# A change to a kernel

A Trainium2 kernel in raw Bass. Each change is traced through the code before it is run; then its result is given, and at the end why.

## The inputs

From the reference program:

~~~python
D_MODEL = 1024
BATCH = 1
SEQ = 512
DEPTH = 2
CONV_WIDTH = 3
HEAD_DIM = 64
N_HEADS = D_MODEL // HEAD_DIM
N_KV_GROUPS = 4
HEADS_PER_GROUP = N_HEADS // N_KV_GROUPS
N_BRANCH = 3
N_KV_SLOTS = 2 * N_BRANCH
CMP_BLOCK = 32
CMP_STRIDE = 16
CMP_HIDDEN = 256
SLC_BLOCK = 64
N_SELECT = 16
WINDOW = 512
Q_BLOCK = 128
FORCE_BONUS = 1000.0
ROPE_THETA = 10000.0
N_GROUPS = 4
EXPERTS_PER_GROUP = 8
N_EXPERTS = N_GROUPS * EXPERTS_PER_GROUP
TOP_K_INNER = 2
D_EXPERT = D_MODEL // 2
DISPATCH_ROWS = 256
RMS_EPS = 1e-6
kernel_name = 'hybrid_shortconv_nsa_hmoe'
_drawn_inputs = setup_inputs
def setup_inputs(seed: int = 0) -> dict:
    key = jax.random.key(seed)
    ks = iter(jax.random.split(key, 32))
    f32 = jnp.float32
    def nrm(shape, scale):
        return jax.random.normal(next(ks), shape, f32) * scale
    d = D_MODEL
    n_a = DEPTH // 2
    n_b = DEPTH - n_a
    gd = N_KV_GROUPS * HEAD_DIM
    qd = N_HEADS * HEAD_DIM
    cin = CMP_BLOCK * HEAD_DIM
    return {
        'x': nrm((BATCH, SEQ, d), 1.0),
        'positions': jnp.tile(jnp.arange(SEQ, dtype=jnp.int32)[None, :], (BATCH, 1)),
        'norm_mix': 1.0 + nrm((DEPTH, d), 0.02),
        'norm_ffn': 1.0 + nrm((DEPTH, d), 0.02),
        'conv_w_in': nrm((n_a, d, 3 * d), d ** -0.5),
        'conv_w': nrm((n_a, CONV_WIDTH, d), CONV_WIDTH ** -0.5),
        'conv_w_out': nrm((n_a, d, d), d ** -0.5),
        'norm_kv': 1.0 + nrm((d,), 0.02),
        'w_kv': nrm((d, N_KV_SLOTS * gd), d ** -0.5),
        'cmp_pos_k': nrm((CMP_BLOCK, HEAD_DIM), 0.1),
        'cmp_w1_k': nrm((cin, CMP_HIDDEN), cin ** -0.5),
        'cmp_w2_k': nrm((CMP_HIDDEN, HEAD_DIM), CMP_HIDDEN ** -0.5),
        'cmp_pos_v': nrm((CMP_BLOCK, HEAD_DIM), 0.1),
        'cmp_w1_v': nrm((cin, CMP_HIDDEN), cin ** -0.5),
        'cmp_w2_v': nrm((CMP_HIDDEN, HEAD_DIM), CMP_HIDDEN ** -0.5),
        'attn_w_in': nrm((n_b, d, qd + N_BRANCH * N_HEADS), d ** -0.5),
        'attn_w_out': nrm((n_b, qd, d), qd ** -0.5),
        'router_group_w': nrm((DEPTH, d, N_GROUPS), d ** -0.5),
        'router_group_b': nrm((DEPTH, N_GROUPS), 0.01),
        'router_expert_w': nrm((DEPTH, d, N_EXPERTS), d ** -0.5),
        'router_expert_b': nrm((DEPTH, N_EXPERTS), 0.01),
        'expert_w_gate': nrm((DEPTH, N_EXPERTS, d, D_EXPERT), d ** -0.5),
        'expert_w_up': nrm((DEPTH, N_EXPERTS, d, D_EXPERT), d ** -0.5),
        'expert_w_down': nrm((DEPTH, N_EXPERTS, D_EXPERT, d), D_EXPERT ** -0.5),
        'norm_final': 1.0 + nrm((d,), 0.02),
    }
def setup_inputs(seed=0):
    import zlib
    import numpy as np
    out = dict(_drawn_inputs(seed))
    spreads = {}
    factors = {'norm_kv': 6.137,
     'cmp_pos_k': 6.974,
     'router_group_b': 24.514,
     'norm_final': 8.478,
     'cmp_pos_v': 6.065}
    for name, (base, spread) in spreads.items():
        noise = np.random.default_rng([zlib.crc32(name.encode()), seed]).standard_normal(out[name].shape)
        drawn = base * np.exp(spread * noise) if base else spread * noise
        out[name] = __import__('jax').numpy.asarray(drawn.astype(out[name].dtype))
    for name, factor in factors.items():
        out[name] = (out[name] * factor).astype(out[name].dtype)
    return out
~~~

## The kernel

This version passes the check below. Parts that the changes do not touch are left out, as marked.

~~~python
import math
from contextlib import ExitStack
import concourse.bass as bass
from concourse import mybir
ALU = mybir.AluOpType
ACT = mybir.ActivationFunctionType
AX = mybir.AxisListType
F32 = mybir.dt.float32
F32R = mybir.dt.float32r
BF16 = mybir.dt.bfloat16
I32 = mybir.dt.int32
U32 = mybir.dt.uint32
P = 128
S = 512
D = 1024
NT = S // P
NK = D // P
EPS = 1e-6
NEG = -1e30
HD = 64
NH = 16
NG = 4
HPG = NH // NG
NBR = 3
CMP = 32
STRIDE = 16
NCMP = (S - CMP) // STRIDE + 1
NBLK = 32
HID = 256
NJ = CMP // 2
SCALE = HD ** -0.5
# ... lines 32 to 37 left out
E = G * EPG
F = D // 2
KF = F // P
C = 64
N_OVF = 2 * S // C
ROWS = (E + N_OVF) * C
NPIECE = 6
# ... lines 45 to 48 left out
NL = G + E
PAIR = 2
GS = PAIR * C
HK = NK // 2
class Chain:
    def __init__(self, eng, sem, base=0):
        self.eng, self.sem, self.n, self.base = eng, sem, 0, base
    def step(self, ins):
        self.n += 1
        ins.then_inc(self.sem, 1)
        self.eng.wait_ge(self.sem, self.base + self.n)
class Mem:
    pass
def program(nc, a, out):
    with ExitStack() as ctx:
        m = Mem()
        m.a, m.out = a, out
        def sb(name, shape, dt=F32):
            return ctx.enter_context(nc.sbuf_tensor(name, shape, dt))
        def sem(name):
            return ctx.enter_context(nc.semaphore(name))
# ... lines 70 to 73 left out
        m.sem = stage_sem
        m.x = sb("x_res", [P, NT, D])
        m.raw = sb("raw", [P, NPIECE, PIECE])
        m.ident = sb("ident", [P, P])
        m.identb = sb("identb", [P, P], BF16)
        m.before = sb("before", [P, P], BF16)
        m.ones = sb("ones", [P, P], BF16)
        m.iota = sb("iota", [P, GS])
        m.ss = sb("ss", [P, 9])
        m.rstd = sb("rstd", [P, 5, NT])
        m.idx = sb("idx", [P, NT, 2], U32)
# ... lines 85 to 91 stand in the diff
        setup(nc, m)
        with ExitStack() as layer:
            m.rows_y = overlay(nc, "left", ("k0_rows", [P, NT, 2, D], F32))[0]
            moe_memory(nc, m, 0, layer)
            c = overlay(nc, "right", ("c_hT", [P, NK, S], F32), ("c_u", [P, 2, S + 2], F32), ("c_csb", [P, 2, S], F32),
                        ("c_y", [P, 2, S], F32), ("c_zero", [P, S], F32))
            m.xhi, m.xlo = rows_memory(nc, 0, layer)
            with ExitStack() as stage:
                r = Router(nc, m, 0, layer, stage)
                conv_mixer(nc, m, r, *c)
            experts(nc, m, 0, r)
# ... lines 103 to 115 stand in the diff
            experts(nc, m, 1, r)
        final_norm(nc, m)
def moe_memory(nc, m, L, ctx):
    m.load[L] = [m.sem(f"load{L}_{q}") for q in range(NR)]
    m.raw2 = ctx.enter_context(nc.sbuf_tensor(f"raw2_{L}", [P, NR - NPIECE, PIECE], F32))
    m.slot = ctx.enter_context(nc.sbuf_tensor(f"m{L}_slot", [P, NT, 2], F32))
def rows_memory(nc, L, ctx):
    return [ctx.enter_context(nc.sbuf_tensor(f"m{L}_{n}", [P, NT, NK, P], F32R, side="right")) for n in ("xhi", "xlo")]
def overlay(nc, side, *specs):
    with ExitStack() as ctx:
        return [ctx.enter_context(nc.sbuf_tensor(name, shape, dt, side=side)) for name, shape, dt in specs]
def flat(x):
    return x.rearrange("p a b c -> p (a b c)")
# ... lines 129 to 132 left out
def setup(nc, m):
    filled = m.sem("const_filled")
    m.x_in = [m.sem(f"x_in{t}") for t in range(NT)]
    with nc.Block() as block:
# ... lines 137 to 141 left out
        def _(pool):
            pool.memset(m.ident[:], 0.0).then_inc(filled, 1)
# ... lines 144 to 152 left out
            pool.tensor_copy(m.identb[:], m.ident[:]).then_inc(m.ready, 1)
            pool.wait_ge(m.ready, 1)
class Norm:
    def __init__(self, m, name, n):
        self.m, self.n = m, n
        self.sq, self.ms, self.rt = m.sem(name + "_squares"), m.sem(name + "_mean"), m.sem(name + "_root")
        self.own, self.xn = m.sem(name + "_own"), m.sem(name + "_normed")
        self.tr = m.sem(name + "_transposed")
        self.steps = None
    def scalar_tile(self, act, t, junk):
        m = self.m
        act.activation(junk, m.x[:, t, :], ACT.Square, accum_out=m.ss[:, t:t + 1]).then_inc(self.sq, 1)
# ... lines 165 to 172 left out
        self.steps = self.steps or Chain(dve, self.own)
        own, ms, rs, tmp = self.steps, m.ss[:, 4 + t:5 + t], m.rstd[:, self.n, t:t + 1], m.ss[:, 8:9]
# ... lines 175 to 183 left out
    def tensor(self, pe, xn):
        for t in range(NT):
            pe.wait_ge(self.xn, t + 1)
            for k in range(NK):
                tr = pe.transpose(self.m.ps[k][:, t * P:(t + 1) * P], xn[:, t, k::NK], self.m.ident[:])
                if t == NT - 1:
                    tr.then_inc(self.tr, 1)
# ... lines 191 to 193 left out
        self.own, self.added = m.sem(f"k{L}_own"), m.sem(f"k{L}_added")
# ... lines 195 to 221 left out
def conv_mixer(nc, m, r, hT, u, csb, y, zero):
# ... lines 223 to 225 left out
    with ExitStack() as ctx:
        def sb(name, shape, dt=F32):
            return ctx.enter_context(nc.sbuf_tensor(name, shape, dt))
# ... lines 229 to 244 left out
        def _(sp):
# ... lines 246 to 257 left out
            for rows in blank:
                for h in range(2):
                    sp.dma_start(rows[:, h * S:(h + 1) * S], zero[:]).then_inc(s_blank, 16)
# ... lines 261 to 266 left out
        def _(act):
# ... lines 268 to 271 left out
            for k in range(0, NK, 2):
                act.wait_ge(nrm.tr, k + 1)
                act.activation(hT[:, k, :], m.ps[k][:], ACT.Copy, scale=gain[:, k:k + 1]).then_inc(s_ev[0], 1)
            for j in range(NK):
# ... lines 276 to 278 left out
                act.activation(csb[:, j % 2, :], m.ps[3 * (j % 2)][:], ACT.Copy).then_inc(s_cc, 1)
# ... lines 280 to 285 left out
        def _(dve):
# ... lines 287 to 297 left out
            for k in range(1, NK, 2):
                dve.wait_ge(nrm.tr, k + 1)
# ... lines 300 to 316 left out
        def _(pe):
            nrm.tensor(pe, xn)
            for j in range(NK):
# ... lines 320 to 322 left out
                for i, c in enumerate((1, 2, 0)):
                    pe.wait_ge(s_win[n % 2][c], 16 * (n // 2 + 1))
                    for k in range(NK):
                        if j == 0 and i == 0:
                            pe.wait_ge(s_ev[k % 2], k // 2 + 1)
                        mm = pe.matmul(m.ps[3 * (j % 2) + i][:],
                                       win[:, n % 2, k, c, (j % 2) * P:(j % 2 + 1) * P], hT[:, k, :],
                                       start=(k == 0), stop=(k == NK - 1))
                    mm.then_inc(s_proj, 1)
# ... lines 332 to 334 left out
PIECES = (("expert_w_gate", 0), ("expert_w_up", 0), ("expert_w_gate", 1), ("expert_w_up", 1),
# ... lines 336 to 340 left out
    name, half = PIECES[p % NPIECE]
    rows = "e (h p k) n -> h e p (k n)" if name == "expert_w_down" else "e (p h k) n -> h e p (k n)"
# ... lines 343 to 350 left out
class Router:
    def __init__(self, nc, m, L, keep, tmp):
# ... lines 353 to 363 left out
        def sb(ctx, name, shape, dt=F32):
            side = "right" if ctx is keep else "left"
            return ctx.enter_context(nc.sbuf_tensor(f"r{L}_{name}", shape, dt, side=side))
        def sem(name):
            return m.sem(f"r{L}_{name}")
        self.xn, self.hT, self.gb = cut(NT, D), cut(2, NK, P), cut(D)
        self.wr, self.bias, self.lg = cut(NK, NL), cut(NL), cut(NL)
# ... lines 371 to 375 left out
        self.top = sb(keep, "top", [P, 2, NT])
        self.w = sb(keep, "w", [P, 4, NT])
        self.tab, self.tabf = sb(keep, "tab", [1, N_OVF, E]), sb(keep, "tabf", [1, N_OVF + 1])
        self.both = sb(tmp, "both", [P, NT, E], BF16)
        self.t4 = sb(tmp, "t4", [P, 2, G])
        self.c1 = sb(tmp, "c1", [P, 4])
        self.one, self.base = sb(tmp, "one", [P, E]), sb(tmp, "base", [P, 2, E])
# ... lines 383 to 386 left out
        self.s_tr, self.s_ev = sem("transposed"), [sem("hT_act"), sem("hT_dve")]
# ... lines 388 to 392 left out
    def sync_weights(self, sp):
        a, L = self.m.a, self.L
        sp.dma_start(self.gb, a["norm_ffn"][L:L + 1, :].broadcast_to([P, D])).then_inc(self.s_gb, 16)
        with self.nc.allow_non_contiguous_dma(reason="router weights are 1% of the bytes"):
            sp.dma_start(self.wr[:, :, 0:G], a["router_group_w"][L].rearrange("(p k) g -> p k g", k=NK)).then_inc(self.s_w, 16)
            sp.dma_start(self.wr[:, :, G:], a["router_expert_w"][L].rearrange("(p k) g -> p k g", k=NK)).then_inc(self.s_w, 16)
            sp.dma_start(self.bias[:, 0:G], a["router_group_b"][L:L + 1, :].broadcast_to([P, G])).then_inc(self.s_w, 16)
# ... lines 400 to 476 left out
    def low_parts(self, pool):
        for t in range(NT):
            pool.wait_ge(self.s_xhi, t + 1)
            pool.tensor_tensor(self.m.xlo[:, t], by_k(self.xn[:, t, :]), self.m.xhi[:, t].bitcast(F32),
                               ALU.subtract).then_inc(self.s_xlo, 1)
    def vector(self, dve):
        m = self.m
        own = Chain(dve, self.s_own)
# ... lines 485 to 575 left out
        own = Chain(dve, self.s_own2)
# ... lines 577 to 589 left out
def may_wait(eng, s, v):
    if not isinstance(v, int) or v > 0:
        eng.wait_ge(s, v)
def experts(nc, m, L, r):
    with ExitStack() as ctx:
        def sb(name, shape, dt=F32):
            return ctx.enter_context(nc.sbuf_tensor(f"e{L}_{name}", shape, dt))
        def sem(name):
            return m.sem(f"e{L}_{name}")
        pick = sb("pick", [P, 2, NT, GS], F32R)
        rows = sb("rows", [GS, 2, HK, P])
# ... lines 601 to 614 left out
        wait = may_wait
        def pe_gather(pe, n):
            q, h = n // 2, n % 2
            wait(pe, s_rev, n - 1)
            for t in range(NT):
                wait(pe, s_pick, NT * q + t + 1)
                for x in (m.xhi, m.xlo):
                    mm = pe.matmul(ps_r[h][:], pick[:, q % 2, t, :],
                                   x[:, t, h * HK:(h + 1) * HK, :].rearrange("p k q -> p (k q)"),
                                   start=(t == 0 and x is m.xhi), stop=(t == NT - 1 and x is m.xlo))
            mm.then_inc(s_rg, 1)
        def pe_turn(pe, n):
# ... lines 627 to 629 left out
            for k in range(HK):
                tr = pe.transpose(ps_t[h][:, k * GS:(k + 1) * GS], rows[:, h, k, :], m.ident[:])
            tr.then_inc(s_xt, 1)
        def pe_gate_up(pe, c):
            q, u = c // PAIR, c % PAIR
            wait(pe, s_hid, c)
            for b in range(2):
# ... lines 637 to 640 left out
                for kk in range(4):
                    k = 4 * b + kk
                    for i, p in enumerate(pieces):
                        mm = pe.matmul(ps_gu[C - C * i:2 * C - C * i, :], xT[:, q % 2, k, u * C:(u + 1) * C],
                                       ring(m, L, p)[:, kk * F:(kk + 1) * F], start=(k == 0), stop=(k == NK - 1))
                        if kk == 3:
                            mm.then_inc(s_used, 1)
        def pe_transpose(pe, c):
            wait(pe, s_hid, c + 1)
            wait(pe, s_hev, c)
            for i in range(KF):
                h, kk = i // 2, i % 2
                tr = pe.transpose(ps_h[:, i * C:(i + 1) * C], hid[:, h * (F // 2) + kk:(h + 1) * (F // 2):2],
                                  m.ident[0:C, 0:C])
            tr.then_inc(s_ht, 1)
        def pe_down(pe, c):
            wait(pe, s_hev, c + 1)
            wait(pe, s_yev, c - 1)
            for h in range(2):
                p = NPIECE * c + 4 + h
                wait(pe, load[p % NR], p // NR * 16 + 16)
                for kk in range(2):
                    for n in range(2):
                        mm = pe.matmul(ps_y[c % 2][n * C:(n + 1) * C, :], hT[:, 2 * h + kk, :],
                                       ring(m, L, p)[:, kk * D + n * 512:kk * D + (n + 1) * 512],
                                       start=(h == 0 and kk == 0), stop=(h == 1 and kk == 1))
                mm.then_inc(s_used, 1)
# ... lines 668 to 673 left out
        def act_rows(act, n):
            wait(act, s_rg, n + 1)
            wait(act, s_xt, n - 1)
            act.activation(rows[:, n % 2].rearrange("p k q -> p (k q)"), ps_r[n % 2][:], ACT.Copy).then_inc(s_rev, 1)
        def act_step(act, c):
# ... lines 679 to 684 left out
            act.activation(ysb[:, c % 2, :], ps_y[c % 2][:], ACT.Copy).then_inc(s_yev, 1)
# ... lines 686 to 714 left out
        def chunks(eng, step):
            for c in range(E):
                step(c)
            eng.wait_ge(r.s_table, 1)
# ... lines 719 to 727 left out
            def step(c):
                e = c
                if c >= E:
                    e = sp.value_load(m.ovf_e[0:1, c - E + 1:c - E + 2], min_val=0, max_val=E - 1)
                for p in range(NPIECE * c, NPIECE * (c + 1)):
                    if p >= NR:
                        sp.wait_ge(s_used, p - NR + 1)
                        load_piece(sp, m, L, p, e)
# ... lines 736 to 743 left out
        def _(pool):
            pool.wait_ge(r.s_table, 1)
            n = pool.value_load(m.novf[0:1, 0:1], min_val=0, max_val=N_OVF)
            for half in s_st:
                pool.wait_ge(half, E // 2 * 32)
# ... lines 749 to 798 left out
N_SHARED = 2
def shared_kv(nc, m, ctx):
    a = m.a
    NF = 4 + 4 + 8
    NB = NG * NCMP
    def keep(name, shape, dt=F32):
        return ctx.enter_context(nc.sbuf_tensor("a_" + name, shape, dt))
    m.q = keep("q", [P, NK, S])
    m.gates = keep("gates", [P, NT, NH, NBR])
    m.causal = keep("causal", [P, P], BF16)
    with ExitStack() as tmp:
        def sb(name, shape, dt=F32):
            return tmp.enter_context(nc.sbuf_tensor("b_" + name, shape, dt))
# ... lines 812 to 821 left out
        rope, posi = sb("rope", [P, 2, S]), sb("posi", [P, S], I32)
        raw, prod = sb("rawk", [P, 2, S]), sb("prod", [P, 2, 2, S])
        gtmp = sb("gtmp", [P, NT, NH * NBR])
        kc, vc = sb("kc", [P, NG, NBLK]), sb("vc", [P, NG, 2, 2 * HD])
        cmask, cmx, csm = sb("cmask", [P, NT, NBLK]), sb("cmx", [P, 2, NT * HPG]), sb("csm", [P, 2, NT * HPG])
        cvT, two = sb("cvT", [P, 2, 2, S]), sb("two", [P, NG, S])
        cv_flat, two_flat = cvT[:].rearrange("p a b s -> p (a b s)"), two[:].rearrange("p g s -> p (g s)")
        hid, t1 = (cv_flat[:, i * S:(i + 1) * S].rearrange("p (i n) -> p i n", i=2) for i in range(2))
        hT = cv_flat[:, 2 * S:2 * S + 4 * NB].rearrange("p (i k n) -> p i k n", i=2, k=2)
        pc = two_flat[:, 0:2 * S].rearrange("p (b n c) -> p b n c", b=2, c=NBLK)
        pcT = two_flat[:, 2 * S:4 * S].rearrange("p (b q) -> p b q", b=2)
        nrm, arrived = Norm(m, "b", 2), Combine(m, 0)
        FB, VB, SB, PB = (7, 0, 1), (3, 6), (3, 5), (2, 4)
        BANK_G, BANK_T = 4, 6
        HB = (5, 6)
# ... lines 837 to 841 left out
        s_two, s_blk, s_mask, s_zero = m.sem("b_two"), m.sem("b_blocks"), m.sem("b_masks"), m.sem("b_zeroed")
        s_gate, s_g, s_ge = m.sem("b_gate_products"), m.sem("b_gate"), m.sem("b_gate_exp")
        s_hid, s_hs, s_th, s_gelu = m.sem("z_hidden"), m.sem("z_hid_sb"), m.sem("z_tanh"), m.sem("z_gelu")
# ... lines 845 to 851 stand in the diff
            return w.rearrange("(p k) c -> p k c", k=NK)[:, :, c:c + n]
        def rotated_source(i):
            return m.q[:, i - 4, :] if i < 12 else raw[:, i % 2, :]
        block = tmp.enter_context(nc.Block())
        @block.sync
        def _(sp):
# ... lines 858 to 862 left out
            with nc.allow_non_contiguous_dma(reason="small vectors"):
# ... lines 864 to 867 left out
                sp.dma_start(posi[:], a["positions"].broadcast_to([P, S])).then_inc(s_pos, 16)
# ... lines 869 to 871 left out
                for i, c in enumerate("kv"):
                    sp.dma_start(w2[:, i], a[f"cmp_w2_{c}"].rearrange("(k p) n -> p k n", p=P)).then_inc(s_z, 16)
                    sp.dma_start(pos[:, i], a[f"cmp_pos_{c}"].rearrange("(j two) d -> (two d) j", two=2)
                                 ).then_inc(s_z, 16)
                sp.dma_start(wg[:], weight("attn_w_in", NH * HD, NH * NBR)).then_inc(s_wg, 16)
# ... lines 877 to 887 left out
        def _(pool):
            arrived.gathers(pool)
            pool.memset(vc[:], 0.0).then_inc(s_zero, 1)
            pool.memset(kc[:], 0.0).then_inc(s_zero, 1)
# ... lines 892 to 898 stand in the diff
                                   base=t * P - (CMP - 1), pattern=[[-STRIDE, NBLK]],
                                   channel_multiplier=1).then_inc(s_mask, 1)
        @block.scalar
        def _(act):
# ... lines 903 to 906 left out
            def turned(i, k):
                act.wait_ge(nrm.tr, k + 1)
                act.activation((hkv, hq)[i][:, k, :], m.ps[k][:], ACT.Copy, scale=gain[:, i, k:k + 1]
                               ).then_inc((s_kv, s_q)[i][0], 1)
            def compressed_source(i):
                act.wait_ge(s_feat, i + 1)
                act.activation(cvT[:, i // 2, i % 2, :], m.ps[FB[i % 3]][:], ACT.Copy).then_inc(s_raw, 1)
            def rotated(i):
                j, bank = i - 4, m.ps[FB[i % 3]]
# ... lines 916 to 918 left out
                act.activation(rotated_source(i), bank[:], ACT.Copy).then_inc(s_raw, 1)
# ... lines 920 to 925 left out
            def tanh(i):
                act.wait_ge(s_hs, i + 1)
                act.activation(t1[0:NB, i, :], t1[0:NB, i, :], ACT.Tanh, scale=(2 / PI) ** 0.5).then_inc(s_th, 1)
            def cmp_exp(g):
                act.wait_ge(s_cmx, g + 1)
                act.activation(pc[:, g % 2], pc[:, g % 2], ACT.Exp, scale=SCALE).then_inc(s_cex, 1)
            def cmp_transposed(g):
# ... lines 933 to 935 left out
                act.activation(pcT[:, g % 2, :], m.ps[BANK_T][:], ACT.Copy).then_inc(s_cT, 1)
            def cmp_out(g):
                act.wait_ge(s_cpv, g + 1)
                for pair in range(2):
                    act.activation(m.q[:, 2 * g + pair, :], m.ps[PB[pair]][:], ACT.Copy).then_inc(s_co, 1)
# ... lines 941 to 943 left out
            act.activation(rope[:, 0, :], ang[:, 1, :], ACT.Sin).then_inc(s_sin, 1)
            act.activation(rope[:, 1, :], ang[:, 0, :], ACT.Sin).then_inc(s_sin, 1)
# ... lines 946 to 950 left out
            act.activation(gtmp[:], gtmp[:], ACT.Exp, scale=-1.0).then_inc(s_ge, 1)
# ... lines 952 to 976 left out
        def _(dve):
# ... lines 978 to 980 left out
            for i in range(2):
                for k in range(4):
                    dve.wait_ge(nrm.tr, k + 1)
# ... lines 984 to 1004 left out
            def shift(kind):
# ... lines 1006 to 1008 left out
                for g in range(NG):
                    src = cvT[64 * (g % 2):64 * (g % 2) + 64, kind, g // 2, :]
                    dve.tensor_copy(two[0:64, g, :], src)
                    c = dve.tensor_copy(two[64:P, g, 0:S - 1], src[:, 1:S])
                c.then_inc(s_two, 1)
            def blocks(kind):
                dve.wait_ge(s_z, 64)
                dve.wait_ge(s_two, kind + 1)
                for j in range(NJ):
                    src = two[:, :, 2 * j:2 * j + (NCMP - 1) * STRIDE + 1:STRIDE]
                    c = dve.tensor_scalar(blk[:, kind, j], src, pos[:, kind, j:j + 1], None, ALU.add)
                c.then_inc(s_blk, 1)
            def rotate(i):
                j = i - 4
                cos_part, sin_part = prod[:, j % 2, 0, :], prod[:, j % 2, 1, :]
                dve.wait_ge(s_raw, i + 1)
                if j >= 2:
                    dve.wait_ge(s_rot, j - 1)
                if i == 12:
# ... lines 1028 to 1034 stand in the diff
                else:
                    br, g0 = (i - 12) // 2, 2 * (i % 2)
# ... lines 1037 to 1052 stand in the diff
                    dve.wait_ge(s_two, 2)
                h, t = hid[0:NB, i, :], t1[0:NB, i, :]
                own.step(dve.tensor_copy(h, m.ps[HB[i]][0:NB, 0:HID]))
                own.step(dve.tensor_tensor(t, h, h, ALU.mult))
                own.step(dve.tensor_scalar(t, t, 0.044715, 1.0, ALU.mult, ALU.add))
                dve.tensor_tensor(t, t, h, ALU.mult).then_inc(s_hs, 1)
            def gelu_outer(i):
                h, t = hid[0:NB, i, :], t1[0:NB, i, :]
# ... lines 1061 to 1063 left out
            def hidden_turned(i):
                dve.wait_ge(s_tr, i + 1)
                dve.tensor_copy(hT[:, i], m.ps[HB[i]][:, 0:2 * NB].rearrange("p (k n) -> p k n", k=2)).then_inc(s_hT, 1)
            def keys_done():
                dve.wait_ge(s_out, 1)
                dve.wait_ge(s_zero, 4)
                for to in range(2):
                    dve.tensor_copy(kc[64 * to:64 * to + 64, :, 0:NCMP],
                                    m.ps[SB[0]][0:64, 0:NB].rearrange("p (g c) -> p g c", g=NG)).then_inc(s_kc, 1)
            def values_done():
                dve.wait_ge(s_out, 2)
                for h in range(HPG):
                    dve.tensor_copy(vc[NBLK * h:NBLK * h + NCMP, :, h // 2, (h % 2) * HD:(h % 2 + 1) * HD],
                                    m.ps[PB[0]][0:NCMP, 0:NG * HD].rearrange("p (g d) -> p g d", g=NG)).then_inc(s_kc, 1)
            def per_head(x):
                return x.unsqueeze(2).broadcast_to([P, NT * HPG, NBLK])
            def cmp_shift(g):
# ... lines 1081 to 1087 left out
                by_tile = p.rearrange("p (t h) c -> p t h c", t=NT)
                for odd in range(2):
                    own.step(dve.tensor_tensor(
                        by_tile[:, :, odd::2, :],
                        m.ps[SB[odd]][:, 0:NT * 2 * NBLK].rearrange("p (t h c) -> p t h c", t=NT, h=2),
                        cmask[:].unsqueeze(2).broadcast_to([P, NT, 2, NBLK]), ALU.add))
                own.step(dve.tensor_reduce(mxs, p, AX.X, ALU.max))
                own.step(dve.tensor_scalar(mxs, mxs, 0.1 * NEG, None, ALU.max))
                dve.tensor_tensor(p, p, per_head(mxs), ALU.subtract).then_inc(s_cmx, 1)
            def cmp_scale(g):
# ... lines 1098 to 1116 stand in the diff
            signs()
            shift(1)
            blocks(1)
            rotate(4)
# ... lines 1121 to 1150 left out
        def _(pe):
            nrm.tensor(pe, xn)
            def feature(i):
# ... lines 1154 to 1163 left out
                for k in range(NK):
# ... lines 1165 to 1168 left out
                    mm = pe.matmul(m.ps[FB[i % 3]][:], wk[:, n % 2, k, (i % 2) * P:(i % 2 + 1) * P], h[:, k, :],
                                   start=(k == 0), stop=(k == NK - 1))
                mm.then_inc(s_feat, 1)
            def gate_products():
                pe.wait_ge(s_wg, 16)
                for t in range(NT):
                    for k in range(NK):
                        mm = pe.matmul(m.ps[BANK_G][:, t * NH * NBR:(t + 1) * NH * NBR], hq[:, k, t * P:(t + 1) * P],
                                       wg[:, k, :], start=(k == 0), stop=(k == NK - 1))
                mm.then_inc(s_gate, 1)
            def hidden(i):
                pe.wait_ge(s_w1[i], 16)
                pe.wait_ge(s_blk, i + 1)
                for j in range(NJ):
                    mm = pe.matmul(m.ps[HB[i]][0:NB, 0:HID], blk[:, i, j].rearrange("p g c -> p (g c)"), w1[i][:, j, :],
                                   start=(j == 0), stop=(j == NJ - 1))
                mm.then_inc(s_hid, 1)
            def hidden_turn(i):
                pe.wait_ge(s_gelu, i + 1)
                for k in range(2):
                    tr = pe.transpose(m.ps[HB[i]][:, k * NB:(k + 1) * NB], hid[0:NB, i, k * P:(k + 1) * P],
                                      m.ident[0:NB, 0:NB])
                tr.then_inc(s_tr, 1)
            def keys():
                pe.wait_ge(s_z, 64)
                pe.wait_ge(s_hT, 1)
                for k in range(2):
                    mm = pe.matmul(m.ps[SB[0]][0:64, 0:NB], w2[:, 0, k, :], hT[:, 0, k, :], start=(k == 0), stop=(k == 1))
                mm.then_inc(s_out, 1)
            def values_compressed():
                pe.wait_ge(s_hT, 2)
                for g in range(NG):
                    for k in range(2):
                        mm = pe.matmul(m.ps[PB[0]][0:NCMP, g * HD:(g + 1) * HD], hT[:, 1, k, g * NCMP:(g + 1) * NCMP],
                                       w2[:, 1, k, :], start=(k == 0), stop=(k == 1))
                mm.then_inc(s_out, 1)
            def cmp_scores(g):
# ... lines 1206 to 1210 left out
                for t in range(NT):
                    for h in range(HPG):
                        rows = slice(64 * (h % 2), 64 * (h % 2) + 64)
                        c = (2 * t + h // 2) * NBLK
                        mm = pe.matmul(m.ps[SB[h % 2]][:, c:c + NBLK], m.q[rows, 2 * g + h // 2, t * P:(t + 1) * P],
                                       kc[rows, g, :], start=True, stop=True)
                        if t == NT - 1 and h >= 2:
                            mm.then_inc(s_csc, 1)
            def cmp_turn(g):
# ... lines 1220 to 1224 left out
                for t in range(NT):
                    tr = pe.transpose(m.ps[BANK_T][:, t * P:(t + 1) * P],
                                      pc[:, g % 2, t * HPG:(t + 1) * HPG, :].rearrange("p h c -> p (h c)"), m.ident[:])
                tr.then_inc(s_ctr, 1)
            def cmp_product(g):
# ... lines 1230 to 1232 left out
                else:
                    pe.wait_ge(s_kc, 2 + HPG)
                    pe.wait_ge(s_g, 1)
                pe.wait_ge(s_cos, 2 * g + 2)
                for pair in range(2):
                    mm = pe.matmul(m.ps[PB[pair]][:], vc[:, g, pair, :], pcT[:, g % 2, :], start=True, stop=True)
                mm.then_inc(s_cpv, 1)
            def token_major(t):
                if t == 0:
                    pe.wait_ge(s_wv, 32)
                    pe.wait_ge(s_cmx, NG)
                    pe.wait_ge(s_cT, NG)
                if t >= 2:
                    pe.wait_ge(s_vev, t - 1)
                for k in range(NK):
                    mm = pe.matmul(m.ps[VB[t % 2]][:].rearrange("p (b c) -> p b c", b=2), hkv[:, k, t * P:(t + 1) * P],
                                   wv[:, :, k, :], start=(k == 0), stop=(k == NK - 1))
                mm.then_inc(s_tok, 1)
# ... lines 1251 to 1284 left out
def attention(nc, m, r):
    a = m.a
    with ExitStack() as ctx:
        def sb(name, shape, dt=F32):
# ... lines 1289 to 1310 stand in the diff
            sp.dma_start(wout[:], a["attn_w_out"][0].rearrange("(j p) n -> p j n", p=P)).then_inc(s_wo, 16)
            prefetch(sp, m, 1, (0, 1))
            sp.wait_ge(s_oT, len(steps) // N_SHARED)
            r.sync_weights(sp)
# ... lines 1315 to 1317 left out
        def _(pool):
            r.low_parts(pool)
        @block.tensor
        def _(pe):
            def scores(i, pair):
                t, g, b = steps[i]
                n = (t + 1) * P
                if i:
                    pe.wait_ge(s_ex, HPG * (i - 1) + 2 * pair + 2)
                for h in (2 * pair, 2 * pair + 1):
                    rows = slice(64 * (h % 2), 64 * (h % 2) + 64)
                    pe.matmul(m.ps[h][:, 0:n], m.qr[rows, (g * HPG + h) // 2, t * P:(t + 1) * P],
                              m.kT[rows, b, g, 0:n], start=True, stop=False)
                for h in (2 * pair, 2 * pair + 1):
                    pe.matmul(m.ps[h][:, t * P:n], m.identb[:], m.causal[:], start=False, stop=True).then_inc(s_sc, 1)
# ... lines 1333 to 1346 stand in the diff
                o = i // N_SHARED
# ... lines 1348 to 1359 stand in the diff
                for half in range(2):
                    if i < len(steps):
                        scores(i, half)
                    if 2 <= i < len(steps) + 2:
                        values(i - 2, half)
                    if i >= 3:
                        product(i - 3, half)
# ... lines 1367 to 1452 stand in the diff
_INS = ["x", "positions", "norm_mix", "norm_ffn", "conv_w_in", "conv_w", "conv_w_out", "norm_kv", "w_kv",
        "cmp_pos_k", "cmp_w1_k", "cmp_w2_k", "cmp_pos_v", "cmp_w1_v", "cmp_w2_v", "attn_w_in", "attn_w_out",
        "router_group_w", "router_group_b", "router_expert_w", "router_expert_b",
        "expert_w_gate", "expert_w_up", "expert_w_down", "norm_final"]
def kernel(**inputs):
# ... lines 1458 to 1462 left out
    half = HD // 2
    arrays["in_inv_freq"] = (np.float32(10000.0) ** (-np.arange(half, dtype=np.float32) / np.float32(half)))
    a = {name[3:]: nc.dram_tensor(name, v.shape, mybir.dt.from_np(v.dtype), kind="ExternalInput").ap()
         for name, v in arrays.items()}
    out = nc.dram_tensor("out_0", (1, S, D), F32, kind="ExternalOutput").ap()
# ... lines 1468 to 1470 left out
~~~

## The check

Each version is built for the chip and then run in the instruction-level simulator with its race detector on. The run must end, and the outputs must be finite and agree with the reference within bounds. A version can fail by a data race, a semaphore race, a deadlock, NaN or inf, wrong values, a read of memory that it has not written, or a refusal by the build. The simulator fills memory that was never written with NaN and refuses most reads of bytes that still belong to an earlier tile.

## Change 1, to the kernel above

~~~diff
--- before.py
+++ after.py
@@ -85,7 +85,8 @@
         m.wts = sb("wts", [P, NT, 2])
         m.novf = sb("novf", [1, 1], I32)
         m.ovf_e = sb("ovf_e", [1, N_OVF + 1], I32)
-        m.ps = [ctx.enter_context(nc.psum_tensor(f"ps{i}", [P, 512], F32)) for i in range(8)]
+        m.banks = ctx.enter_context(nc.psum_tensor("ps", [P, 8, 512], F32))
+        m.ps = [m.banks[:, i, :] for i in range(8)]
         m.slots_y = nc.dram_tensor("slots_y", (ROWS, D), F32, kind="Internal").ap()
         m.ready = sem("constants_ready")
         m.load = {}
@@ -103,13 +104,15 @@
         recycle_semaphores(nc, m)
         with ExitStack() as layer:
             m.kT, m.v, m.qr, m.spare = overlay(
-                nc, "left", ("a_kT", [P, 2, NG, S], F32), ("a_v", [P, NT, 2, NG, 2, HD], F32R),
+                nc, "left", ("a_kT", [P, 2, NG, S], F32), ("a_v", [P, 2, NT, 2, NG, HD], F32),
                 ("a_qr", [P, NK, S], F32), ("a_spare", [P, 4 * PIECE], F32))
             rows_y = overlay(nc, "left", ("k1_rows", [P, NT, 2, D], F32))[0]
             moe_memory(nc, m, 1, layer)
+            m.v = m.v[:, 0]
             with ExitStack() as stage:
                 shared_kv(nc, m, stage)
                 m.rows_y = rows_y
+                m.prT = overlay(nc, "right", ("t_prT", [P, 4, NT, S], F32))[0]
                 m.xhi, m.xlo = rows_memory(nc, 1, layer)
                 r = Router(nc, m, 1, layer, stage)
                 attention(nc, m, r)
@@ -845,7 +848,7 @@
         s_tr, s_hT, s_out, s_kc = m.sem("z_tr"), m.sem("z_hT"), m.sem("z_out"), m.sem("z_kc")
         s_csc, s_cmx, s_cex, s_cpn = (m.sem("t_cmp_" + n) for n in ("scores", "shifted", "exp", "scaled"))
         s_ctr, s_cT, s_cpv, s_co = (m.sem("t_cmp_" + n) for n in ("tr", "pT", "pv", "out"))
-        s_tok, s_cv, s_vev = m.sem("b_tokens"), m.sem("b_cv"), m.sem("b_v_evicted")
+        s_tok, s_vev = m.sem("b_tokens"), m.sem("b_v_evicted")
         cols = [("w_kv", 0), ("w_kv", 256)] + [("attn_w_in", 256 * i) for i in range(4)] + [("w_kv", 512), ("w_kv", 1024)]
         def weight(name, c, n):
             w = a[name] if name == "w_kv" else a[name][0]
@@ -892,7 +895,7 @@
             pool.memset(cmask[:], 0.0).then_inc(s_zero, 1)
             pool.memset(m.causal[:], 0.0).then_inc(s_zero, 1)
             pool.wait_ge(s_zero, 4)
-            pool.affine_select(out=m.causal[:], in_=m.causal[:], compare_op=ALU.is_ge, fill=NEG, base=0,
+            pool.affine_select(out=m.causal[:], in_=m.causal[:], compare_op=ALU.is_ge, fill=-NEG, base=0,
                                pattern=[[-1, P]], channel_multiplier=1).then_inc(s_mask, 1)
             for t in range(NT):
                 pool.affine_select(out=cmask[:, t, :], in_=cmask[:, t, :], compare_op=ALU.is_ge, fill=NEG,
@@ -1028,7 +1031,11 @@
                     dve.wait_ge(s_hid, 2)
                 dve.tensor_tensor(cos_part, rotated_source(i), rope[:, 0, :], ALU.mult).then_inc(s_cos, 1)
                 dve.wait_ge(s_swap, j + 1)
-                own.step(dve.tensor_tensor(sin_part, sin_part, rope[:, 1, :], ALU.mult))
+                if i < 12:
+                    own.step(dve.tensor_tensor(sin_part, sin_part, rope[:, 1, :], ALU.mult))
+                else:
+                    own.step(dve.scalar_tensor_tensor(out=sin_part, in0=sin_part, scalar=-SCALE, in1=rope[:, 1, :],
+                                                      op0=ALU.mult, op1=ALU.mult))
                 dve.wait_ge(s_cos, j + 1)
                 if i < 12:
                     r = dve.tensor_tensor(m.qr[:, i - 4, :], cos_part, sin_part, ALU.add)
@@ -1037,16 +1044,16 @@
                     for g in range(2):
                         rows = slice(64 * g, 64 * g + 64)
                         for to in range(2):
-                            r = dve.tensor_tensor(m.kT[64 * to:64 * to + 64, br, g0 + g, :], prod[rows, j % 2, 0, :],
-                                                  prod[rows, j % 2, 1, :], ALU.add)
+                            r = dve.scalar_tensor_tensor(
+                                out=m.kT[64 * to:64 * to + 64, br, g0 + g, :], in0=prod[rows, j % 2, 0, :], scalar=-SCALE,
+                                in1=prod[rows, j % 2, 1, :], op0=ALU.mult, op1=ALU.add)
                 r.then_inc(s_rot, 1)
             def gates_copy():
                 dve.wait_ge(s_gate, 1)
                 dve.tensor_copy(gtmp[:], m.ps[BANK_G][:, 0:NT * NH * NBR].rearrange("p (t n) -> p t n", t=NT)).then_inc(s_g, 1)
             def gates_done():
                 dve.wait_ge(s_ge, 1)
-                own.step(dve.tensor_scalar(gtmp[:], gtmp[:], 1.0, None, ALU.add))
-                own.step(dve.reciprocal(m.gates[:].rearrange("p t h b -> p t (h b)"), gtmp[:]))
+                own.step(dve.tensor_scalar(m.gates[:].rearrange("p t h b -> p t (h b)"), gtmp[:], 1.0, None, ALU.add))
             def gelu_inner(i):
                 dve.wait_ge(s_hid, i + 1)
                 if i == 0:
@@ -1098,19 +1105,15 @@
                 dve.wait_ge(s_cex, g + 1)
                 p, sums = pc[:, g % 2], csm[:, g % 2, :]
                 own.step(dve.tensor_reduce(sums, p, AX.X, ALU.add))
-                own.step(dve.tensor_scalar(sums, sums, 1e-30, None, ALU.max))
+                by_tile = sums.rearrange("p (t h) -> p t h", t=NT)
+                own.step(dve.scalar_tensor_tensor(out=by_tile, in0=by_tile, scalar=1e-30,
+                                                  in1=m.gates[:, :, g * HPG:(g + 1) * HPG, 0],
+                                                  op0=ALU.max, op1=ALU.mult))
                 own.step(dve.reciprocal(sums, sums))
-                own.step(dve.tensor_tensor(sums.rearrange("p (t h) -> p t h", t=NT),
-                                           sums.rearrange("p (t h) -> p t h", t=NT),
-                                           m.gates[:, :, g * HPG:(g + 1) * HPG, 0], ALU.mult))
                 dve.tensor_tensor(p, p, per_head(sums), ALU.mult).then_inc(s_cpn, 1)
             def values(t):
                 dve.wait_ge(s_tok, t + 1)
-                v_hi, v_lo = m.v[:, t, :, :, 0, :], m.v[:, t, :, :, 1, :]
-                src = m.ps[VB[t % 2]][:].rearrange("p (b g d) -> p b g d", b=2, g=NG)
-                dve.tensor_copy(v_hi, src).then_inc(s_cv, 1)
-                dve.wait_ge(s_cv, t + 1)
-                dve.tensor_tensor(v_lo, src, v_hi.bitcast(F32), ALU.subtract).then_inc(s_vev, 1)
+                dve.tensor_copy(m.v[:, t].rearrange("p b g d -> p (b g d)"), m.ps[VB[t % 2]][:]).then_inc(s_vev, 1)
             angles()
             shift(0)
             blocks(0)
@@ -1289,22 +1292,27 @@
             return ctx.enter_context(nc.sbuf_tensor("t_" + name, shape, dt))
         oT = m.q
         wout = m.raw[:, 2:6, :].rearrange("p q (j n) -> p (q j) n", n=D)
-        pr = m.spare[:, 0:3 * HPG * S].rearrange("p (b h s) -> p b h s", b=3, h=HPG)
-        prT_hi, prT_lo = (flat(x[:]).rearrange("p (b j q) -> p b j q", b=2, j=NT) for x in (m.xhi, m.xlo))
-        mx = sb("mx", [P, 2, HPG])
-        sm = sb("sm", [P, 3, HPG])
+        NB = 4
+        pr = m.spare[:].rearrange("p (b h s) -> p b h s", b=NB, h=HPG)
+        prT = m.prT
+        mn = sb("mn", [P, 2, HPG])
+        sm = sb("sm", [P, NB, HPG])
+        TB, OB = (4, 5, 7), 6
         s_wo = m.sem("t_wout_in")
-        s_sc, s_mx, s_ex, s_factor = m.sem("t_scores"), m.sem("t_max"), m.sem("t_exp"), m.sem("t_factor")
-        s_scaled = [m.sem("t_scaled_dve"), m.sem("t_scaled_act")]
-        BY_ACT = (1, 2, 3)
-        s_tr, s_pv, s_oT = m.sem("t_tr"), m.sem("t_pv"), m.sem("t_oT")
-        s_prT_hi, s_prT_lo = m.sem("t_prT_hi"), m.sem("t_prT_lo")
+        s_sc, s_mn, s_ex, s_factor = m.sem("t_scores"), m.sem("t_min"), m.sem("t_exp"), m.sem("t_factor")
+        s_scaled, s_tr, s_pv, s_oT = m.sem("t_scaled"), m.sem("t_tr"), m.sem("t_pv"), m.sem("t_oT")
+        s_prT = {"act": m.sem("t_prT_act"), "dve": m.sem("t_prT_dve")}
         s_own = m.sem("t_own")
         steps = [(t, g, b) for t in range(NT) for g in range(NG) for b in range(N_SHARED)]
         before = [sum(t + 1 for t, g, b in steps[:i]) for i in range(len(steps) + 1)]
+        mover = ["dve" if b == 1 and j == 0 and t < 2 else "act" for t, g, b in steps for j in range(t + 1)]
         def half_of(i, half):
             n = steps[i][0] + 1
             return range((n + 1) // 2) if half == 0 else range((n + 1) // 2, n)
+        def wait_moved(eng, n):
+            eng.wait_ge(s_prT[mover[n]], mover[:n + 1].count(mover[n]))
+        def bank(n):
+            return m.ps[TB[n % 3]]
         block = ctx.enter_context(nc.Block())
         @block.sync
         def _(sp):
@@ -1333,14 +1341,13 @@
             def values(i, half):
                 for j in half_of(i, half):
                     n = before[i] + j
-                    if n >= 2:
-                        pe.wait_ge(s_prT_lo, n - 1)
+                    if n >= 3:
+                        wait_moved(pe, n - 3)
                     for h in range(HPG):
                         if j == 0:
-                            same = [x for x in range(HPG) if (x in BY_ACT) == (h in BY_ACT)]
-                            pe.wait_ge(s_scaled[h in BY_ACT], len(same) * i + same.index(h) + 1)
-                        tr = pe.transpose(m.ps[4 + n % 2][:, h * P:(h + 1) * P], pr[:, i % 3, h, j * P:(j + 1) * P],
-                                          m.ident[:])
+                            pe.wait_ge(s_scaled, HPG * i + h + 1)
+                        c = (2 * (h % 2) + h // 2) * P
+                        tr = pe.transpose(bank(n)[:, c:c + P], pr[:, i % NB, h, j * P:(j + 1) * P], m.ident[:])
                     tr.then_inc(s_tr, 1)
             def product(i, half):
                 t, g, b = steps[i]
@@ -1348,12 +1355,11 @@
                 if b == 0 and o >= 2 and half == 0:
                     pe.wait_ge(s_oT, o - 1)
                 for j in half_of(i, half):
-                    n = before[i] + j
-                    pe.wait_ge(s_prT_lo, n + 1)
-                    for p in (prT_hi, prT_lo):
-                        mm = pe.matmul(m.ps[6 + o % 2][:], m.v[:, j, b, g, :, :].rearrange("p h d -> p (h d)"),
-                                       p[:, i % 2, j, :], start=(b == 0 and j == 0 and p is prT_hi),
-                                       stop=(b == N_SHARED - 1 and j == t and p is prT_lo))
+                    wait_moved(pe, before[i] + j)
+                    for odd in range(2):
+                        mm = pe.matmul(m.ps[OB][HD * odd:HD * odd + HD, o % 2 * 2 * P:(o % 2 + 1) * 2 * P],
+                                       m.v[:, j, b, g, :], prT[:, i % NB, j, odd * 2 * P:(odd + 1) * 2 * P],
+                                       start=(b == 0 and j == 0), stop=(b == N_SHARED - 1 and j == t))
                     if j == t:
                         mm.then_inc(s_pv, 1)
             for i in range(len(steps) + 3):
@@ -1367,86 +1373,65 @@
             pe.wait_ge(s_wo, 16)
             pe.wait_ge(s_oT, len(steps) // N_SHARED)
             r.tensor(pe, oT, wout)
+        def move(eng, name, copy, i, half):
+            if i >= NB and half == 0:
+                eng.wait_ge(s_pv, i - NB + 1)
+            for j in half_of(i, half):
+                n = before[i] + j
+                if mover[n] == name:
+                    eng.wait_ge(s_tr, n + 1)
+                    copy(prT[:, i % NB, j, :], bank(n)[:]).then_inc(s_prT[name], 1)
         @block.vector
         def _(dve):
             own = Chain(dve, s_own)
-            def maxima(i, pair):
-                t, g, b = steps[i]
-                for h in (2 * pair, 2 * pair + 1):
-                    dve.wait_ge(s_sc, HPG * i + h + 1)
-                    top = dve.tensor_reduce(mx[:, i % 2, h:h + 1], m.ps[h][:, 0:(t + 1) * P], AX.X, ALU.max)
-                own.step(top)
-                pair_mx = mx[:, i % 2, 2 * pair:2 * pair + 2]
-                dve.tensor_scalar(pair_mx, pair_mx, -SCALE, None, ALU.mult).then_inc(s_mx, 1)
+            def minima(i, pair):
+                n = (steps[i][0] + 1) * P
+                dve.wait_ge(s_sc, HPG * i + 2 * pair + 2)
+                dve.tensor_reduce(mn[:, i % 2, 2 * pair:2 * pair + 2], m.banks[:, 2 * pair:2 * pair + 2, 0:n], AX.X,
+                                  ALU.min).then_inc(s_mn, 1)
             def scale(i):
                 t, g, b = steps[i]
+                f = sm[:, i % NB, :]
                 dve.wait_ge(s_ex, HPG * (i + 1))
-                own.step(dve.tensor_scalar(sm[:, i % 3, :], sm[:, i % 3, :], 1e-30, None, ALU.max))
-                own.step(dve.reciprocal(sm[:, i % 3, :], sm[:, i % 3, :]))
-                dve.tensor_tensor(sm[:, i % 3, :], sm[:, i % 3, :], m.gates[:, t, g * HPG:(g + 1) * HPG, 1 + b],
-                                  ALU.mult).then_inc(s_factor, 1)
+                own.step(dve.scalar_tensor_tensor(out=f, in0=f, scalar=1e-30,
+                                                  in1=m.gates[:, t, g * HPG:(g + 1) * HPG, 1 + b],
+                                                  op0=ALU.max, op1=ALU.mult))
+                dve.reciprocal(f, f).then_inc(s_factor, 1)
                 dve.wait_ge(s_factor, i + 1)
                 for h in range(HPG):
-                    if h not in BY_ACT:
-                        p = pr[:, i % 3, h, 0:(t + 1) * P]
-                        dve.tensor_scalar(p, p, sm[:, i % 3, h:h + 1], None, ALU.mult).then_inc(s_scaled[0], 1)
-            def low_parts(i, half):
-                for j in half_of(i, half):
-                    n = before[i] + j
-                    dve.wait_ge(s_prT_hi, n + 1)
-                    dve.tensor_tensor(prT_lo[:, i % 2, j, :], m.ps[4 + n % 2][:], prT_hi[:, i % 2, j, :].bitcast(F32),
-                                      ALU.subtract).then_inc(s_prT_lo, 1)
+                    p = pr[:, i % NB, h, 0:(t + 1) * P]
+                    dve.tensor_scalar(p, p, sm[:, i % NB, h:h + 1], None, ALU.mult).then_inc(s_scaled, 1)
             def out(o):
                 t, g = o // NG, o % NG
                 dve.wait_ge(s_pv, N_SHARED * (o + 1))
-                for part in range(2):
-                    src = m.ps[6 + o % 2][HD * part:HD * part + HD, :].rearrange("p (j two q) -> p j two q", j=2, two=2)
-                    for odd in range(2):
-                        dst = oT[64 * odd:64 * odd + 64, 2 * g:2 * g + 2, t * P:(t + 1) * P]
-                        c = dve.tensor_tensor(dst, src[:, :, odd, :], dst, ALU.add)
-                    if part == 0:
-                        own.step(c)
-                c.then_inc(s_oT, 1)
+                dst = oT[:, 2 * g:2 * g + 2, t * P:(t + 1) * P]
+                src = m.ps[OB][:, o % 2 * 2 * P:(o % 2 + 1) * 2 * P].rearrange("p (j q) -> p j q", j=2)
+                dve.tensor_tensor(dst, src, dst, ALU.add).then_inc(s_oT, 1)
             for i in range(len(steps) + 3):
                 for half in range(2):
                     if i < len(steps):
-                        maxima(i, half)
+                        minima(i, half)
                     if half == 0 and 1 <= i <= len(steps):
                         scale(i - 1)
                     if 2 <= i < len(steps) + 2:
-                        low_parts(i - 2, half)
+                        move(dve, "dve", dve.tensor_copy, i - 2, half)
                 if i >= 4 and (i - 4) % N_SHARED == 0:
                     out((i - 4) // N_SHARED)
             r.vector(dve)
         @block.scalar
         def _(act):
             def exps(i, pair):
-                t, g, b = steps[i]
-                if i >= 3 and pair == 0:
-                    act.wait_ge(s_tr, before[i - 2])
-                n = (t + 1) * P
-                act.wait_ge(s_mx, 2 * i + pair + 1)
+                if i >= NB and pair == 0:
+                    act.wait_ge(s_tr, before[i - NB + 1])
+                n = (steps[i][0] + 1) * P
+                act.wait_ge(s_mn, 2 * i + pair + 1)
                 for h in (2 * pair, 2 * pair + 1):
-                    act.activation(pr[:, i % 3, h, 0:n], m.ps[h][:, 0:n], ACT.Exp, bias=mx[:, i % 2, h:h + 1],
-                                   scale=SCALE, accum_out=sm[:, i % 3, h:h + 1]).then_inc(s_ex, 1)
-            def scale_by_act(i):
-                act.wait_ge(s_factor, i + 1)
-                for h in BY_ACT:
-                    p = pr[:, i % 3, h, 0:(steps[i][0] + 1) * P]
-                    act.activation(p, p, ACT.Copy, scale=sm[:, i % 3, h:h + 1]).then_inc(s_scaled[1], 1)
-            def high_parts(i, half):
-                if i >= 2 and half == 0:
-                    act.wait_ge(s_pv, i - 1)
-                for j in half_of(i, half):
-                    n = before[i] + j
-                    act.wait_ge(s_tr, n + 1)
-                    act.activation(prT_hi[:, i % 2, j, :], m.ps[4 + n % 2][:], ACT.Copy).then_inc(s_prT_hi, 1)
+                    act.activation(pr[:, i % NB, h, 0:n], m.ps[h][:, 0:n], ACT.Exp, bias=mn[:, i % 2, h:h + 1],
+                                   scale=-1.0, accum_out=sm[:, i % NB, h:h + 1]).then_inc(s_ex, 1)
             for i in range(len(steps) + 2):
                 for half in range(2):
                     if i >= 2:
-                        high_parts(i - 2, half)
-                    if half == 1 and 1 <= i <= len(steps):
-                        scale_by_act(i - 1)
+                        move(act, "act", lambda dst, src: act.activation(dst, src, ACT.Copy), i - 2, half)
                     if i < len(steps):
                         exps(i, half)
             r.scalar(act)
~~~

### Trace

1. The hunks, in order.
 - PSUM becomes one tensor `m.banks` [P,8,512]; `m.ps[i]` are views of it.
 - `a_v` goes from hi/lo F32R to F32 [P,2,NT,2,NG,HD], sliced by `m.v[:, 0]`. `t_prT` is overlaid on the right before `rows_memory`.
 - `s_cv` goes.
 - The causal fill becomes `-NEG`.
 - `rotate` multiplies keys by `-SCALE`.
 - `m.gates` now holds 1+exp(-x). `cmp_scale` multiplies by it before the reciprocal.
 - `values(t)` is one copy.
 - Attention: `NB = 4`, `TB = (4, 5, 7)`, `OB = 6`, a `mover` table, minima in place of maxima, one output bank in two column halves, and all scaling on DVE.

2. PSUM tensor. 8*512*4 = 16384 bytes per partition is exactly PSUM, and view i starts at i*2048, so each view is one bank. Matmul outputs stay within a view. `m.banks[:, 2*pair:2*pair+2, 0:n]` reduces the innermost axis to [P,2], matching `mn[:, i % 2, 2*pair:2*pair+2]`. The Trainium skill's advanced-details page says one instruction may read several banks. Closed.

3. Sign algebra. For i >= 12, sin becomes (sin * -SCALE) * rope, and kT = cos * -SCALE + sin. The score is therefore s' = -SCALE*qk. Masked entries get +1e30. `bias=mn`, `scale=-1.0` gives exp(-s' + min s') = exp(score - max), and masked entries give 0. Each key operand pair starts at one partition, 64*g. Closed.

4. Gates. The factor is 1/(max(sum,1e-30)*(1+exp(-x))), equal to sigmoid/sum. For a fully masked compressed row the sum is 0: the reciprocal is at most 1e30 and p is 0, so the product is 0. The gates are written by `own.step(...)` on the engine that later reads them. Closed.

5. V. The old size is 4*2*4*2*64*4 = 16384 bytes and the new 2*4*2*4*64*4 = 16384. PSUM columns are (b, g, d), as is `m.v[:, t]` flattened. `s_vev` follows the single copy, and `token_major` waits for t-1 from t = 2. Removing `s_cv` leaves no printed waiter. Closed.

6. Space and aliasing. `t_prT` is 4*4*512*4 = 32768 bytes. `xhi` and `xlo` are 16384 each, so they cover the same range after the overlay is released. The old code kept prT in those bytes as well. `pr` needs 4*4*512 = 8192 elements. The wout view (8*1024 over 4 pieces) gives PIECE = 2048, so `spare` holds 8192. Router weight loads wait for all 16 `s_oT`, after every product and hence every transpose. Closed.

7. Is `pr` reused too soon? At i = 4, ACT waits `s_tr` >= before[1] = 1: step 0's transpose is finished, and it waited for all four scalings of step 0, so `sm[:, 0]` is free too. At i = 31 it waits before[28], all transposes through step 27. `mn[:, i % 2]` is rewritten only after scores(i), whose wait on `s_ex` of step i-1 implies that step i-2's reads ended. Closed.

8. Transpose banks. n = 0,1,2,3 use 4,5,7,4. At n = 3 PE waits for move 0. `mover[n]` is listed in the order of before[i]+j, and each engine's count is cumulative: for t = 0, b = 0 is ACT and b = 1 is DVE. n = 3 (step 3) waits ACT count 1. A move at i = 4 waits `s_pv` >= 1, so prT slot 0 has been consumed. Closed.

9. Head order. c for h = 0..3 is 0, 256, 128, 384. Columns 0:256 hold heads 0 and 2, and 256:512 hold 1 and 3. `product` writes odd = 0 to partitions 0:64 and odd = 1 to 64:128, and oT wants head 2j+odd at partition 64*odd, slot 2g+j. The values are right. Both matmuls use all 128 rows, so they are different column tiles, not row tiles.

10. Accumulation bits. o even uses columns 0:256 of bank 6 and o odd uses 256:512. The start of o+1 clears bits over the whole bank and its quadrants, but group o has issued its stop and only its data is needed. Odd 0 and odd 1 lie in different quadrants. No partial sum is lost.

11. Deadlock. In iteration i, PE needs `s_ex` of i-1 and `s_scaled` of i-2, which DVE makes in iteration i-1. ACT's move(i-2, 0) follows values(i-2, 0). exps(i, 0) needs minima(i, 0), which needs scores(i, 0). `out(o)` at i = 2o+4 needs product 2o+1, PE iteration 2o+4; values there need DVE moves that precede `out`. The last is o = 15 at i = 34. No cycle.

12. Is bank 6 exclusive between PE and DVE? Take o = 0. DVE's `out(0)` waits `s_pv` >= 2, then reads `m.ps[OB][:, 0:256]` on all partitions. PE's next writer is product(2), o = 1, b = 0, into columns 256:512 of the same bank. Its guard is `if b == 0 and o >= 2 and half == 0: pe.wait_ge(s_oT, o - 1)`, which is skipped for o = 1. For o = 2 the wait is for `s_oT` >= 1, so `out(0)` is complete but `out(1)` is not. In general product(2o+2) never waits for `out(o)`.

13. Could another wait order them? PE reaches product(2o+2) in iteration 2o+5. It first passes scores(2o+5, 0), waiting for exps of step 2o+4 pair 0; that needs minima(2o+4, 0), issued on DVE before `out(o)`. values(2o+3, 0) needs scale(2o+3), also in DVE iteration 2o+4 before `out(o)`. The moves of step 2o+2 are in that iteration or on ACT, again before `out(o)`. Minima(2o+5, 0), the first DVE work after `out(o)`, gates only exps(2o+5, 0), not product(2o+2, 0). No printed chain reaches from completion of `out(o)` to the PE write.

14. Does disjointness of columns help? The Trainium skill's PSUM page says that a TensorE write and a VectorE read in one bank and quadrant at once raise `PSUM_COLLISION`, disjoint columns included, and asks for guards by bank. `out` reads all four quadrants and product(2o+2) writes all four. The old code alternated `6 + o % 2`, which separated them. This pair occurs at each of the 15 output transitions.

15. Remaining places. Scores banks 0 to 3: DVE reads a pair, then ACT after `s_mn`, then PE after `s_ex`. Bank 4, 5 or 7 is rewritten only after its move. After attention `r.tensor` waits for all `s_oT`. These close.

16. Weighing. Algebra, layout, slot counts and progress all close. One fault stands: bank 6 is written for output o+1 while DVE may still read output o, and nothing orders the two. Bytes never overlap, so only a check by bank meets it; the check's race category names bank conflicts. The forecast is a PSUM bank conflict in attention, with some chance that the timing or the detector's granularity lets it by.

Verdict before the run: it fails with a data race (chance of passing: 40 in 100).

### Result

The version failed with a data race.

~~~text
PsumBankConflict: PSUM bank conflict (core 0): PE WRITE(ps) and the earlier DVE READ(ps) both use PSUM bank 6, partitions 0-31, and nothing orders them: the earlier instruction is DVE instruction #723 and engine PE is only synchronized with DVE instructions through #721.
Prior Instruction I-9234 : DVE TensorTensor wait:S[t_pv]>=2 out=[dt.float32@a_q_set:[[4096, 128], [512, 2], [1, 128]]] in=[dt.float32@ps_set+3072:[[4096, 128], [1, 256]], dt.float32@a_q_set:[[4096, 128], [512, 2], [1, 128]]] op=AluOpType.add  update:S[t_oT]++1
Current Instruction I-7998 :  PE Matmult wait:S[t_prT_act]>=2 out=[dt.float32@ps_set+3328:[[4096, 64], [1, 256]]] in=[dt.float32@t_prT_set+4096:[[8192, 128], [1, 256]], dt.float32@a_v_set+64:[[4096, 128], [1, 64]]] start_tensor_calc=True stop_tensor_calc=False tile_size=(128, 64) tile_position=(0, 0) 
~~~

## Trying a fix

Step 12 found this fault: the read at ps_set+3072 behind `t_pv` >= 2 is `out(0)`, and the write at ps_set+3328 is the first matmul of `product(2)`. The repair must make each output wait for its predecessor's reader; bank 6 has no free twin.

~~~diff
--- before.py
+++ after.py
@@ -1353,6 +1353,6 @@
                 t, g, b = steps[i]
                 o = i // N_SHARED
-                if b == 0 and o >= 2 and half == 0:
-                    pe.wait_ge(s_oT, o - 1)
+                if b == 0 and o >= 1 and half == 0:
+                    pe.wait_ge(s_oT, o)
                 for j in half_of(i, half):
                     wait_moved(pe, before[i] + j)
~~~

`product(2o+2)` now waits for `s_oT` >= o + 1, which `out(o)` raises on completion, so no read of bank 6 remains open. The new risk is a deadlock: PE waits in iteration 2o+5, while `out(o)` ends DVE iteration 2o+4 and needs only PE work through iteration 2o+4 and earlier moves. No cycle follows. A fault hidden behind the first bank conflict, perhaps in left-out router lines, is the remaining doubt. Chance of passing: 88 in 100.

The patched version passed the check.

The run confirms that the wait for `s_oT` >= `o` closes the bank conflict without a deadlock; the patched version was not run on a chip. It cures the fault and keeps the change whole, giving up the overlap of `out(o)` with `product(2o+2)`. "must make each output wait" is too strong: taking bank 7 back from `TB`, with `TB[n % 2]` and `wait_moved(pe, n - 2)` from n = 2 on, could restore alternating output banks.

## Why change 1 failed

The Trainium skill's PSUM page decides the case: two engines are kept apart per bank and 32-partition quadrant, disjoint columns included. Before the change `m.ps[6 + o % 2]` alternated banks, so a guard that reached only two outputs back was enough.

The fault could show on a chip too: the page reports `PSUM_COLLISION` and mostly wrong read data, measured when such accesses overlap. No chip run of this kernel is given.

The trace in hindsight. The forecast was right, and by the real cause. Steps 12 to 14 decided it: the skipped guard at o = 1, the search for another chain, and the bank-by-quadrant rule against disjoint columns. The failing run settles step 16's doubt about the detector's granularity: the bank is reported although the columns differ. The stated chance of 40 was high for a race traced to 15 transitions. One statement in step 16 does not hold: the check's list of failures names a data race but not bank conflicts, so its text gave no support there. Step 6 inferred PIECE from the wout view, its definition being left out, and step 5 spoke only of printed waiters.

To carry over. When a change packs two alternating PSUM outputs into halves of one bank, recheck every guard that relied on the alternation. Where they share the bank and a 32-partition quadrant, the next output's first matmul there must be ordered after the other engine's read of the previous output, even though the columns are disjoint.
